# A change to a kernel

A Trainium2 kernel in raw Bass. Each change is traced through the code before it is run; then its result is given, and at the end why.

## The inputs

From the reference program:

~~~python
D_MODEL = 1024
BATCH = 1
SEQ = 256
DEPTH = 2
DEC_BATCH = 8
DEC_SEQ = 4
PAST_LEN = 2048
PAGE_SIZE = 128
MIX = D_MODEL
HEAD_DIM = 64
A_W = MIX // 4
B_W = (3 * MIX) // 8
C_W = MIX - A_W - B_W
A_DK = HEAD_DIM
A_DV = HEAD_DIM
A_HEADS = A_W // A_DV
B_BD = HEAD_DIM
B_BLOCKS = B_W // B_BD
C_DK = HEAD_DIM
C_DV = HEAD_DIM
C_HEADS = C_W // C_DV
LRU_C = 8.0
CONV_W = 4
CHUNK = 64
DN_CONV_CH = 2 * C_HEADS * C_DK + C_W
IN_SPLITS = (A_HEADS * A_DK, A_HEADS * A_DK, A_W, A_W, B_W, B_W,
             C_HEADS * C_DK, C_HEADS * C_DK, C_W, C_W, C_HEADS, C_HEADS)
N_IN = sum(IN_SPLITS)
PEER_HEADS = 8
PEER_DQ = 128
PEER_NKEYS = 128
PEER_TOPK = 16
PEER_N = PEER_NKEYS * PEER_NKEYS
PEER_BLOCK = 256
EPS = 1e-6
kernel_name = 'hymba_hgrn2_rglru_gdn_peer_step'
~~~

The reference program's inputs, by name, type and shape:

~~~text
x_prompt: float32 [1, 256, 1024]
x_sample: float32 [8, 4, 1024]
state_hgrn: float32 [2, 8, 4, 64, 64]
state_lru_h: float32 [2, 8, 384]
state_lru_conv: float32 [2, 8, 3, 384]
state_dn: float32 [2, 8, 6, 64, 64]
state_dn_conv: float32 [2, 8, 3, 1152]
c_prompt: float32 [1, 1024]
c_sample: float32 [8, 1024]
w_ada: float32 [2, 1024, 6144]
b_ada: float32 [2, 6144]
norm1_g: float32 [2, 1024]
norm2_g: float32 [2, 1024]
w_in: float32 [2, 1024, 3340]
lb_param: float32 [2, 256]
a_norm_g: float32 [2, 64]
lru_conv_w: float32 [2, 4, 384]
lru_conv_b: float32 [2, 384]
lru_wa: float32 [2, 6, 64, 64]
lru_ba: float32 [2, 384]
lru_wx: float32 [2, 6, 64, 64]
lru_bx: float32 [2, 384]
lru_L: float32 [2, 384]
dn_conv_w: float32 [2, 4, 1152]
dn_A_log: float32 [2, 6]
dn_dt_bias: float32 [2, 6]
dn_norm_g: float32 [2, 64]
w_out: float32 [2, 1024, 1024]
peer_wq: float32 [2, 1024, 1024]
peer_k1: float32 [2, 128, 64]
peer_k2: float32 [2, 128, 64]
peer_u: float32 [2, 16384, 1024]
peer_v: float32 [2, 16384, 1024]
final_norm_g: float32 [1024]
~~~

## The kernel

This version passes the check below. Parts that the changes do not touch are left out, as marked.

~~~python
from contextlib import ExitStack, contextmanager
import concourse.bass as bass
from concourse import mybir
F32 = mybir.dt.float32
BF16 = mybir.dt.bfloat16
F32R = mybir.dt.float32r
U32 = mybir.dt.uint32
ALU = mybir.AluOpType
ACT = mybir.ActivationFunctionType
AX = mybir.AxisListType.X
ds = bass.ds
P = 128
D = 1024
# ... lines 14 to 16 left out
NB, NS = 8, 4
NT = NP + NB * NS
EPS = 1e-6
HD = 64
CONV = 4
A_PAIRS, B_TILES, C_PAIRS = 2, 3, 3
# ... lines 23 to 34 left out
T_GATE1 = T_SCALE2 + KD
T_OUT = T_GATE1 + KD
# ... lines 37 to 57 left out
                  ("lb_on", 1), ("keys", NKEYS), ("lru_h", B_TILES * NB),
                  ("lru_conv", B_TILES * NB * (CONV - 1)), ("dn_conv", 9 * NB * (CONV - 1))):
    SMALL[_name] = (_at, _at + _n)
    _at += _n
SMALL_W = _at
# ... lines 63 to 69 stand in the diff
KEEP_W = 3 * P + 1
OUTS = {}
_at = 0
for _name, _n in (("p_h", B_TILES), ("s_h", B_TILES * NB), ("p_lc", B_TILES * 3), ("s_lc", B_TILES * NB * 3),
                  ("p_dc", 9 * 3), ("s_dc", 9 * NB * 3)):
# ... lines 75 to 89 left out
class Area:
    def __init__(self, tensor, at=0):
        self.tensor, self.at = tensor, at
    def take(self, *shape, dtype=None):
        n = 1
        for s in shape:
            n *= s
        ap = self.tensor[:, self.at:self.at + n]
        self.at += n
        assert self.at <= self.tensor.shape[1]
        if dtype is not None:
            ap = ap.bitcast(dtype)
        names = "abcd"[:len(shape)]
        if len(shape) > 1:
            ap = ap.rearrange(f"p ({' '.join(names)}) -> p {' '.join(names)}", **dict(zip(names, shape)))
        return ap
def spread(ap, axis, n):
    ap = ap.unsqueeze(axis)
    shape = list(ap.shape)
    shape[axis] = n
    return ap.broadcast_to(shape)
# ... lines 111 to 120 left out
class Memory:
    def __init__(self, nc, ctx):
# ... lines 123 to 138 left out
        self.iota = self.keep[:, 2 * P:3 * P]
        self.eps = self.keep[:, 3 * P:3 * P + 1]
# ... lines 141 to 148 left out
        self.qkv = a.take(9, NT)
        self.mixed = a.take(KD, NT)
# ... lines 151 to 172 left out
    def mix(self, name):
        return self.mixc[:, MIXC[name][0]:MIXC[name][1]]
# ... lines 175 to 182 left out
def load_tiles(eng, m, stream, l, first, end):
    for n in range(first, end):
# ... lines 185 to 187 left out
def load_many(eng, m, stream, l, first, end):
    turns = (end - first) // RING
    with eng.Fori(0, turns) as g:
        for j in range(RING):
            n = first + j
            eng.wait_ge(m.done[n % RING], g + n // RING)
            eng.dma_start(m.ring[:, n % RING, :], stream[l, g * RING + n, :, :]).then_inc(m.loaded[n % RING], 16)
    load_tiles(eng, m, stream, l, first + turns * RING, end)
def normalise(link, m):
    link(link.eng.reciprocal(m.rms[:, :], m.rms[:, :]))
    link(link.eng.tensor_tensor(m.h[:, :, :], m.x[:, :, :], spread(m.rms[:, :], 1, KD), ALU.mult))
def modulate(link, m, which, last=None):
# ... lines 200 to 204 left out
    link(v.tensor_tensor(hs, hs, spread(m.gain[:, which, :, 1:], 3, NS), ALU.mult))
    v.tensor_tensor(hs, hs, spread(m.mod[:, shift:shift + KD, 1:], 3, NS), ALU.add).then_inc(last, 1)
# ... lines 207 to 210 left out
def split_high(eng, m, s, first, g, j, half):
    t, q = first + j, 2 * j + half
# ... lines 213 to 215 left out
    eng.activation(m.parts[:, q % PARTS, 0, :], half_tile(m, t, half), ACT.Copy).then_inc(s["hi_ready"], 1)
def split_low(eng, m, s, first, g, j, half):
    t, q = first + j, 2 * j + half
    eng.wait_ge(s["hi_ready"], g * 2 * RING + (q + 1))
    eng.tensor_tensor(m.parts[:, q % PARTS, 1, :], half_tile(m, t, half), m.parts[:, q % PARTS, 0, :].bitcast(F32),
                      ALU.subtract).then_inc(m.done[t % RING] if half else s["lo_ready"], 1)
def wait_low(eng, m, s, first, g, j, half):
    t = first + j
# ... lines 224 to 227 left out
def each_tile(eng, first, end, body):
    assert first % RING == 0
    turns = end // RING
    with eng.Fori(first // RING, turns) as g:
# ... lines 232 to 235 left out
def split_product(pe, m, s, first, g, j, hr, out):
    for half in range(2):
        hi, lo = part(m, 2 * j + half, 0), part(m, 2 * j + half, 1)
        pe.wait_ge(s["hi_ready"], g * 2 * RING + (2 * j + half + 1))
        for k in range(KD // 2):
            kk = half * KD // 2 + k
            for side in range(2):
                pe.matmul(out, hi[:, k, :], hr[:, side, kk, :], start=(kk + side == 0), stop=False)
        wait_low(pe, m, s, first, g, j, half)
        for k in range(KD // 2):
# ... lines 246 to 257 stand in the diff
    return mm
def add_bias(link, m, first, end, psum):
    link(link.eng.tensor_tensor(m.mod[:, first * KD:end * KD, :],
                                psum[:, 0:(end - first) * KD * 9].rearrange("p (t c) -> p t c", c=9),
                                spread(m.par("b_ada")[:, first * KD:end * KD], 2, 1 + NB), ALU.add))
def norm_gain(link, m, which):
    scale = m.mod[:, (3 * which + 1) * KD:(3 * which + 2) * KD, :]
    link(link.eng.scalar_tensor_tensor(m.gain[:, which, :, :], scale, 1.0, spread(m.par(("norm1", "norm2")[which]), 2, 1 + NB),
# ... lines 266 to 278 left out
def project_block(nc, m, l, hr, stream, small_in, mixc_in, state_in):
    names = ("small_loaded mixc_loaded states_loaded squares_ready sums_ready root_ready mod_summed mod_ready "
             "h_ready step z_out pads_ready rows_out hi_ready lo_ready parts_used h_hi h_lo")
    with signals(nc, names) as s, nc.psum_tensor("ps_z", [P, 4, 512], F32) as ps_z, \
            nc.psum_tensor("ps_sum", [P, 512], F32) as ps_sum, nc.psum_tensor("ps_mod", [P, 512], F32) as ps_mod, \
            nc.Block() as block:
        tok_ps = ps_sum
        rows = Area(m.big, m.free).take(2, D)[0:9, :, :]
# ... lines 287 to 297 left out
        def _(act):
            act.activation(m.square[:, :, :], m.x[:, :, :], ACT.Square).then_inc(s["squares_ready"], 1)
            act.wait_ge(s["sums_ready"], 1)
            act.activation(m.rms[:, :], ps_sum[:, 0:NT], ACT.Sqrt, bias=m.eps, scale=1.0 / D).then_inc(s["root_ready"], 1)
            for c in range(EARLY_ADA):
                m.wait_done(act, (c + 1) * KD - 1)
                if c >= 2:
                    act.wait_ge(s["mod_summed"], c - 1)
                act.activation(rows[:, c % 2, :], ps_z[0:9, 2 * (c % 2):2 * (c % 2) + 2, :].rearrange("p a b -> p (a b)"),
                               ACT.Copy).then_inc(s["rows_out"], 1)
# ... lines 308 to 343 left out
        def _(v):
            link = Chain(v, s["step"])
            v.wait_ge(s["root_ready"], 1)
            normalise(link, m)
            v.wait_ge(s["small_loaded"], 16)
            v.wait_ge(s["mod_summed"], EARLY_ADA)
# ... lines 350 to 360 left out
        def _(pe):
# ... lines 362 to 364 left out
            mm.then_inc(s["sums_ready"], 1)
            def turn(c):
                pe.wait_ge(s["rows_out"], c + 1)
                turn_rows(pe, m, rows[:, c % 2, :], ps_mod[:, c * 9 * KD:]).then_inc(s["mod_summed"], 1)
            for c in range(EARLY_ADA):
                if c >= 2:
                    pe.wait_ge(s["rows_out"], c - 1)
                cond_rows(pe, m, T_ADA + c * KD, ps_z[0:9, 2 * (c % 2):2 * (c % 2) + 2, :])
# ... lines 373 to 382 left out
            pe.wait_ge(s["root_ready"], 1)
            w = m.tile(T_BETA)
            for t, (a, b) in enumerate(((0, 128), (128, 256), (256, 288))):
                for k in range(KD):
                    mm = pe.matmul(tok_ps[0:b - a, 12 * t:12 * t + 12], m.h[:, k, a:b], w[:, k, 0:12],
                                   start=(k == 0), stop=(k == KD - 1))
# ... lines 389 to 395 stand in the diff
        yb = f.take(B_TILES, XW)
        yc = f.take(9, XW)
        xcb = f.take(B_TILES, NT)
        rgate = f.take(B_TILES, NT)
        igate = f.take(B_TILES, NT)
# ... lines 401 to 404 left out
        hext = f.take(B_TILES, SW)
        sp_in = f.take(B_TILES + 3 * C_HEADS)
        sp_w = f.take(B_TILES + 3 * C_HEADS)
        sp_s = f.take(B_TILES + 3 * C_HEADS)
        sp_z = f.take(B_TILES + 3 * C_HEADS)
# ... lines 410 to 415 stand in the diff
        @block.sync
        def _(sp):
            load_many(sp, m, stream, l, T_SHIFT2 + RING, T_GATE1 + RING)
        @block.tensor
        def _(pe):
            cond_rows(pe, m, T_SHIFT2, ps[0:9, 6:8, :])
# ... lines 422 to 424 left out
            for g in range(2):
                for t in range(B_TILES):
                    n = g * B_TILES + t
                    mm = pe.matmul(ps[:, n, 0:NT], w[:, n * P:(n + 1) * P], xcb[:, t, :], start=True, stop=True)
            mm.then_inc(m.done[T_GATE % RING], 1)
            pe.wait_ge(s["rows_out"], 1)
# ... lines 431 to 442 stand in the diff
            act.activation(sp_w, sp_w, ACT.Exp, scale=-1.0)
            act.activation(alog, m.par("a_log"), ACT.Exp).then_inc(s["soft_exp"], 1)
            act.activation(m.beta[:, :, :], m.tok[:, :, 0:C_HEADS], ACT.Sigmoid)
            def rows_out(n, last):
                m.wait_done(act, last)
                act.activation(rows[:, n, :], ps[0:9, 6:8, :].rearrange("p a b -> p (a b)"), ACT.Copy).then_inc(s["rows_out"], 1)
            rows_out(0, T_GATE - 1)
            m.wait_done(act, T_GATE)
            for g, (dst, bias) in enumerate(((rgate, "ba"), (igate, "bx"))):
                for t in range(B_TILES):
                    i = act.activation(dst[:, t, :], ps[:, g * B_TILES + t, 0:NT], ACT.Sigmoid,
                                       bias=m.par(bias)[:, t:t + 1])
# ... lines 455 to 457 left out
            for t in range(B_TILES):
                act.activation(th[:, t, :], rgate[:, t, :], ACT.Tanh, scale=sp_in[:, t:t + 1])
            for t in range(B_TILES):
                i = act.activation(a[:, t, :], rgate[:, t, :], ACT.Exp, scale=sp_in[:, t:t + 1])
            i.then_inc(s["a_ready"], 1)
            act.wait_ge(s["conv_c"], 1)
            act.activation(m.qkv[:, :, 0:NP], yc[:, :, 0:NP], ACT.Silu)
            act.activation(batched(m.qkv[:, :, NP:NT]), ysamp(yc), ACT.Silu).then_inc(s["qkv_ready"], 1)
            act.wait_ge(s["qkv_ready"], 1)
            act.activation(sq[:, :, :], m.qkv[:, 0:6, :], ACT.Square).then_inc(s["qk_squares"], 1)
            rows_out(1, T_GATE1 - 1)
# ... lines 469 to 475 stand in the diff
            pool.memset(aext[:, :, NP:SW].rearrange("p k (b s) -> p k b s", b=NB)[:, :, :, 0:1], 0.0)
            pool.tensor_copy(bext[:, :, NP:SW].rearrange("p k (b s) -> p k b s", b=NB)[:, :, :, 0],
                             m.par("lru_h").rearrange("p (k b) -> p k b", k=B_TILES)).then_inc(s["resets_ready"], 1)
            for ext, pn, sn, n in ((m.xb, "p_lc", "s_lc", B_TILES), (m.xc, "p_dc", "s_dc", 9)):
                pool.tensor_copy(m.out(pn).rearrange("p (k c) -> p k c", k=n), ext[:, :, XP - 3:XP])
                i = pool.tensor_copy(m.out(sn).rearrange("p (k b c) -> p k b c", k=n, b=NB),
                                 ext[:, :, XP:XW].rearrange("p k (b s) -> p k b s", b=NB)[:, :, :, NS:NS + 3])
            i.then_inc(s["outs_ready"], 1)
            pool.wait_ge(s["outs_ready"], 1)
            pool.wait_ge(s["resets_ready"], 1)
        @block.vector
        def _(v):
            link = Chain(v, s["step"])
            def conv(y, ext, t, w, bias=None):
                if bias is None:
                    link(v.tensor_scalar(y[:, t, 0:YW], ext[:, t, 0:YW], w[:, 4 * t:4 * t + 1], None, ALU.mult))
                else:
                    link(v.tensor_scalar(y[:, t, 0:YW], ext[:, t, 0:YW], w[:, 4 * t:4 * t + 1], bias, ALU.mult, ALU.add))
# ... lines 494 to 498 left out
            link(v.tensor_tensor(sp_in[:, nsp:].rearrange("p (t h) -> p t h", t=3), m.tok[:, :, C_HEADS:],
                                 spread(m.par("dt_bias"), 1, 3), ALU.add))
# ... lines 501 to 509 left out
            link(v.reciprocal(sp_z, sp_z))
# ... lines 511 to 518 left out
            link(v.scalar_tensor_tensor(m.decay[:, :, :], sp_in[:, nsp:].rearrange("p (t h) -> p t h", t=3), -1.0,
                                        spread(alog, 1, 3), ALU.mult, ALU.mult))
# ... lines 521 to 525 left out
            v.wait_ge(s["resets_ready"], 1)
# ... lines 527 to 531 left out
            v.wait_ge(s["root_ready"], 1)
            link(v.tensor_tensor(bext[:, :, 0:NP], th[:, :, 0:NP], xcb[:, :, 0:NP], ALU.mult))
            link(v.tensor_tensor(bext[:, :, NP:SW].rearrange("p k (b s) -> p k b s", b=NB)[:, :, :, 1:],
                                 batched(th[:, :, NP:NT]), batched(xcb[:, :, NP:NT]), ALU.mult))
            link(v.tensor_tensor_scan(flat(hext), flat(aext), flat(bext), 0.0, ALU.mult, ALU.add))
            hs = hext[:, :, NP:SW].rearrange("p k (b s) -> p k b s", b=NB)
            link(v.tensor_tensor(m.mixed[:, 2:5, 0:NP], hext[:, :, 0:NP], m.zact[:, 8:11, 0:NP], ALU.mult))
            link(v.tensor_tensor(batched(m.mixed[:, 2:5, NP:NT]), hs[:, :, :, 1:], batched(m.zact[:, 8:11, NP:NT]), ALU.mult))
# ... lines 540 to 549 stand in the diff
def hgrn_block(nc, m, l):
    C = 8
    BLOCKS = NP // C
    TB = P // C
    TOK = ((0, P), (P, P), (NP, NB * NS))
    names = ("step pool_step lb_ready lb_out f_ready gates_ready qt_ready pairs_ready sums_ready kt_ready turned "
             "kt_out values_done vm_ready u_ready u_out scan_ready inter_ready products_ready")
    with signals(nc, names) as s, nc.psum_tensor("ps_sums", [P, 2, 2, 512], F32) as ps_sums, \
            nc.psum_tensor("ps_outer", [P, 4, 512], F32) as ps_outer, nc.Block() as block:
# ... lines 559 to 576 left out
        after = f.take(A_PAIRS, BLOCKS, HD)
        v = m.zact[:, 4:6, :]
        o = m.mixed[:, 0:2, :]
# ... lines 580 to 591 left out
        def _(act):
            act.wait_ge(s["lb_ready"], 1)
            act.activation(lb, lb, ACT.Sigmoid).then_inc(s["lb_out"], 1)
            for tt in range(3):
                n = TOK[tt][1]
                act.wait_ge(s["turned"], tt + 1)
                act.activation(flat(ktt[0:n, tt, :, :]), ps_outer[0:n, tt, 0:2 * P], ACT.Copy)
                act.activation(vtok[0:n, tt, :], ps_outer[0:n, tt, 2 * P:4 * P], ACT.Copy).then_inc(s["kt_out"], 1)
            act.wait_ge(s["scan_ready"], 4)
            act.activation(m.states[:, 0:A_PAIRS, 0, :], after[:, :, BLOCKS - 1, :], ACT.Copy)
        @block.gpsimd
        def _(pool):
# ... lines 604 to 618 left out
            pool.wait_ge(s["gates_ready"], 1)
            pool.tensor_tensor(qt[:, :, :], q[:, :, :], since[:, :, :], ALU.mult).then_inc(s["qt_ready"], 1)
            def mask_v(turn):
                if turn < 4:
                    tt, hb, n = turn // 2, turn % 2, P
                    mask = m.mix("block_rows")[:, hb * TB // 2:(hb + 1) * TB // 2]
                else:
                    tt, n, mask = 2, NB * NS, m.mix("batch_rows")[0:NB * NS, :]
                if turn >= 2:
                    pool.wait_ge(s["u_ready"], 2 * turn - 2)
                for h in range(4):
                    i = pool.tensor_tensor(vm[0:n, turn % 2, h, :, :],
                                         spread(vtok[0:n, tt, h * HD:(h + 1) * HD], 1, TB // 2),
                                         spread(mask[0:n], 2, HD), ALU.mult)
# ... lines 633 to 637 left out
        def _(pe):
            def distance(d):
                pe.wait_ge(s["products_ready"], d + 1)
                for sample in kinds(d):
                    w = A_PAIRS * (NB * (NS - d) if sample else BLOCKS * (C - d))
                    src = (pair_s if sample else pair_p)[:, d % 2, 0:w]
                    mm = pe.matmul(ps_sums[:, d % 2, int(sample), 0:w], m.mix("block_ones"), src, start=True, stop=True)
                mm.then_inc(s["sums_ready"], 1)
# ... lines 646 to 648 left out
            for tt, (t0, n) in enumerate(TOK):
# ... lines 650 to 653 left out
                mm.then_inc(s["turned"], 1)
            for d in range(2, C):
                distance(d)
            def inter(pair, r, t, n, state):
                rows = slice(r * HD, (r + 1) * HD)
                return pe.matmul(ps_sums[rows, 0, pair, t:t + n], state[rows], qt[rows, pair, t:t + n], start=True, stop=True)
            def read_states(turn):
                pe.wait_ge(s["scan_ready"], turn + 1)
                for b in range(turn * TB // 2 + 1, min((turn + 1) * TB // 2 + 1, BLOCKS)):
                    for pair in range(A_PAIRS):
                        for r in range(2):
                            mm = inter(pair, r, C * b, C, after[:, pair, b - 1, :])
                return mm
            for turn in range(4):
                tt = turn // 2
                pe.wait_ge(s["vm_ready"], turn + 1)
                for pair in range(A_PAIRS):
# ... lines 671 to 673 left out
                    for r in range(2):
                        rows = slice(r * HD, (r + 1) * HD)
                        mm = pe.matmul(ps_outer[rows, n % 4, :], ktt[:, tt, pair, rows],
# ... lines 677 to 690 left out
            for pair in range(A_PAIRS):
                for r in range(2):
                    rows = slice(r * HD, (r + 1) * HD)
                    mm = pe.matmul(ps_outer[rows, pair, :], ktt[0:NB * NS, 2, pair, rows], vm[0:NB * NS, 0, 2 * pair + r, :, :],
# ... lines 695 to 699 left out
        def _(ve):
            link = Chain(ve, s["step"])
# ... lines 702 to 724 left out
            def values(d):
                ve.wait_ge(s["sums_ready"], d + 1)
# ... lines 727 to 743 left out
            ve.tensor_tensor_scan(flat(since), flat(start0), flat(start1), 0.0, ALU.mult, ALU.add).then_inc(
                s["gates_ready"], 1)
# ... lines 746 to 750 left out
            for turn in range(4):
                ve.wait_ge(s["u_ready"], 2 * turn + 2)
                for j in range(TB // 2):
                    b = turn * TB // 2 + j
                    for pair in range(A_PAIRS):
                        new, add = after[:, pair, b, :], ps_outer[:, (2 * turn + pair) % 4, j * HD:(j + 1) * HD]
                        if b == 0:
                            i = ve.tensor_copy(new, add)
                        else:
                            i = ve.scalar_tensor_tensor(new, after[:, pair, b - 1, :],
# ... lines 761 to 772 left out
def flat(ap):
    return ap.rearrange("p a b -> p (a b)")
def delta_block(nc, m, l):
# ... lines 776 to 780 left out
    with signals(nc, names) as s, nc.psum_tensor("ps_1", [P, 1024], F32) as ps1, \
            nc.psum_tensor("ps_2", [P, 1024], F32) as ps2, nc.psum_tensor("ps_3", [P, 1024], F32) as ps3, \
            nc.psum_tensor("ps_4", [P, 1024], F32) as ps4, nc.Block() as block:
# ... lines 784 to 823 left out
        def _(pe):
            for g, (t0, n, tt) in enumerate(GROUPS):
# ... lines 826 to 840 left out
                for h in range(H):
                    k = head(m.qkv[:, 3:6, t0:t0 + n], h, n)
                    pe.matmul(at(ps3, h, P, n)[0:n], k, head(kb, h, n), start=True, stop=True)
                    mm = pe.matmul(at(ps4, h, P, n)[0:n], k, head(m.qkv[:, 0:3, t0:t0 + n], h, n), start=True, stop=True)
# ... lines 845 to 848 left out
            for g0 in ((0, 1), (2,)):
                for lv in range(levels(GROUPS[g0[0]][1])):
                    for b, g in enumerate(g0):
# ... lines 852 to 854 left out
                        if last_turn[b] is not None:
# ... lines 856 to 926 left out
        def _(act):
# ... lines 928 to 953 left out
            for g, (t0, n, tt) in enumerate(GROUPS):
# ... lines 955 to 961 left out
                i = act.activation(m.mixed[:, 5:8, t0:t0 + n],
# ... lines 963 to 966 left out
        def _(v):
            link = Chain(v, s["step"])
            for g, (t0, n, tt) in enumerate(GROUPS):
                neg = m.mix("neg") if n == P else m.mix("neg_s")
# ... lines 971 to 979 left out
                for r in range(2):
                    rows = slice(r * HD, (r + 1) * HD)
                    link(v.tensor_tensor(kb[rows, :, 0:n], m.qkv[rows, 3:6, t0:t0 + n], half(ps2, r, n), ALU.mult))
                    link(v.tensor_tensor(vb[g][rows, :, 0:n], m.qkv[rows, 6:9, t0:t0 + n], half(ps2, r, n), ALU.mult))
# ... lines 984 to 996 left out
                link(v.tensor_tensor(qe[g][:, :, 0:n], m.qkv[:, 0:3, t0:t0 + n], eg[g][:, :, 0:n], ALU.mult))
                v.wait_ge(s["glast_exp"], g + 1)
                v.tensor_tensor(kd[g][:, :, 0:n], m.qkv[:, 3:6, t0:t0 + n], gl[:, :, 0:n], ALU.mult).then_inc(s["kd_mul"], 1)
# ... lines 1000 to 1003 left out
                link(v.tensor_copy(tm[g][0:n, :, 0:n], spread(m.ident[0:n, 0:n], 1, H)))
                link(v.tensor_copy(um[g][0:n, :, 0:n], spread(m.ident[0:n, 0:n], 1, H)))
# ... lines 1006 to 1012 left out
            def mask(turn):
# ... lines 1014 to 1017 left out
                link(v.tensor_tensor(cm[0:n, b, :, 0:n], ntm[g][0:n, :, 0:n],
                                     spread(m.mix("levels")[0:n, lv * P:lv * P + n], 1, H), ALU.mult))
# ... lines 1020 to 1032 left out
            for q in range(C_PAIRS):
                link(v.tensor_tensor(nkm[:, q, :, :], spread(nke[2][:, q, 0:NB * NS], 1, NB),
                                     m.mix("batch_cols").rearrange("p (b t) -> p b t", b=NB), ALU.mult))
# ... lines 1036 to 1038 left out
            for g, (t0, n, tt) in enumerate(GROUPS):
# ... lines 1040 to 1047 left out
                else:
                    v.wait_ge(s["e_out"], g + 1)
                    for h in range(H):
                        link(v.tensor_tensor(emb[0:n, h, :, :], spread(em[0:n, h, :], 1, NB),
                                             spread(m.mix("batch_rows")[0:n, :], 2, HD), ALU.mult))
# ... lines 1053 to 1060 left out
def residual(link, m, which, psum, tmp):
    v, gate = link.eng, (3 * which + 2) * KD
    for k in range(KD):
        link(v.scalar_tensor_tensor(m.x[:, k, 0:NP], psum[:, k, 0:NP], m.mod[:, gate + k, 0:1], m.x[:, k, 0:NP],
                                    ALU.mult, ALU.add))
    link(v.tensor_tensor(batched(tmp), batched(psum[:, :, NP:NT]), spread(m.mod[:, gate:gate + KD, 1:], 3, NS), ALU.mult))
# ... lines 1067 to 1079 stand in the diff
            sp.dma_start(state_out[l, :, :], m.states.rearrange("p a b c -> p (a b c)")).then_inc(s["states_saved"], 16)
            load_tiles(sp, m, stream, l, T_GATE1 + RING, T_U + RING)
            sp.wait_ge(s["outs_saved"], 16)
            sp.wait_ge(s["states_saved"], 16)
        @block.scalar
        def _(act):
            def rows_out(last):
                m.wait_done(act, last)
                act.activation(rows, ps[0:9, 5:7, :].rearrange("p a b -> p (a b)"), ACT.Copy).then_inc(s["rows_out"], 1)
# ... lines 1089 to 1095 stand in the diff
            act.wait_ge(s["sums2"], 1)
            act.activation(m.rms[:, :], ps[:, 0, 0:NT], ACT.Sqrt, bias=m.eps, scale=1.0 / D).then_inc(s["root2"], 1)
            rows_out(T_QUERY - 1)
            act.wait_ge(s["h_ready"], 1)
            act.activation(hr[:, 0, :, :], m.h[:, :, :], ACT.Copy).then_inc(s["hi_ready"], 1)
            for h in range(HEADS):
                m.wait_done(act, T_QUERY + h)
                act.activation(m.query[:, h, :], ps[:, (h + 1) % 8, 0:NT], ACT.Copy).then_inc(s["query_out"], 1)
            act.wait_ge(s["query_out"], HEADS)
            act.wait_ge(s["hi_ready"], 1)
        @block.vector
# ... lines 1107 to 1117 stand in the diff
            add_bias(link, m, 2, 3, ps[:, 7, :])
            v.sem_inc(s["mod_read"], 1)
            m.wait_done(v, T_GATE2 - 1)
            residual(link, m, 0, ps, tmp)
            v.sem_inc(s["x_ready"], 1)
# ... lines 1123 to 1125 left out
            v.wait_ge(s["h_ready"], 1)
            v.wait_ge(s["rows_turned"], 2)
            add_bias(link, m, 5, 6, ps[:, 0, :])
            v.sem_inc(s["mod_read"], 1)
            v.wait_ge(s["hi_ready"], 1)
# ... lines 1131 to 1141 stand in the diff
            for n in range(KD):
                m.wait_tile(pe, T_OUT + n)
                if n == 7:
                    pe.wait_ge(s["mod_read"], 1)
                w = m.tile(T_OUT + n)
                for k in range(KD):
                    mm = pe.matmul(ps[:, n, 0:NT], w[:, k, :], m.mixed[:, k, :], start=(k == 0), stop=(k == KD - 1))
                mm.then_inc(m.done[(T_OUT + n) % RING], 1)
            pe.wait_ge(s["squares2"], 1)
            for k in range(KD):
                mm = pe.matmul(ps[:, 0, 0:NT], m.ones, m.square[:, k, :], start=(k == 0), stop=(k == KD - 1))
            mm.then_inc(s["sums2"], 1)
            cond_rows(pe, m, T_GATE2, ps[0:9, 5:7, :])
            pe.wait_ge(s["rows_out"], 2)
            turn_rows(pe, m, rows, ps[:, 0, :]).then_inc(s["rows_turned"], 1)
            pe.wait_ge(s["h_ready"], 1)
            for h in range(HEADS):
                m.wait_tile(pe, T_QUERY + h)
                if (h + 1) % 8 == 0:
                    pe.wait_ge(s["mod_read"], 2)
                w = m.tile(T_QUERY + h)
                for k in range(KD):
                    mm = pe.matmul(ps[:, (h + 1) % 8, 0:NT], w[:, k, :], m.h[:, k, :], start=(k == 0), stop=(k == KD - 1))
                mm.then_inc(m.done[(T_QUERY + h) % RING], 1)
def experts_block(nc, m, l, hr, stream):
# ... lines 1167 to 1170 left out
    names = "step score_ps score_out found act_out hi_ready lo_ready parts_used"
    with signals(nc, names) as s, nc.psum_tensor("ps_s", [P, 2048], F32) as ps_s, \
            nc.psum_tensor("ps_u", [P, RING, 512], F32) as ps_u, nc.Block() as block:
# ... lines 1174 to 1194 left out
        def _(act):
# ... lines 1196 to 1201 left out
            def gelu(g, j):
                act.wait_ge(s["parts_used"], g * 2 * RING + (2 * (j + 1) + PARTS))
                act.activation(m.act[:, ds(g * RING + j, 1), :].squeeze(1), ps_u[:, j, 0:NT],
# ... lines 1205 to 1230 left out
        def _(v):
            link = Chain(v, s["step"])
# ... lines 1233 to 1240 left out
            for tt in range(3):
# ... lines 1242 to 1247 left out
                link(v.tensor_tensor(c, spread(b[:, 0, :, :], 3, TOPK), spread(b[:, 1, :, :], 2, TOPK), ALU.add))
# ... lines 1249 to 1255 left out
                for side, op, arg in ((0, ALU.logical_shift_right, 4), (1, ALU.bitwise_and, 15)):
                    link(v.tensor_single_scalar(m.posp[r, :], m.pos[r, :], arg, op))
                    link(v.tensor_copy(m.posf[r, :], m.posp[r, :]))
                    link(v.tensor_tensor(m.hit[r, :, :], spread(m.posf[r, :], 2, TOPK), spread(m.iota[r, 0:TOPK], 1, HEADS * TOPK),
                                         ALU.is_equal))
                    keys = m.bestf[r, side * HEADS:(side + 1) * HEADS, :]
                    hit = m.hit[r, :, :].rearrange("p (h k) a -> p h k a", h=HEADS)
                    link(v.tensor_tensor(hit, hit, spread(keys, 2, TOPK), ALU.mult))
                    link(v.tensor_reduce(m.sel[r, side, tt, :], m.hit[r, :, :], AX, ALU.add))
                v.sem_inc(s["found"], 1)
def gates_block(nc, m, l):
    TT = 96
    GROUP = 4
# ... lines 1269 to 1275 stand in the diff
        e = m.sel[0:TT, 2, :, :].rearrange("p t (h k) -> p t h k", h=HEADS)
        total = m.rms[0:TT, 0:3 * HEADS].rearrange("p (t h) -> p t h", h=HEADS)
        first, second = onehot[:, 0, :, :, :], onehot[:, 1, :, :, :]
        @block.scalar
        def _(act):
            act.activation(m.sel[0:TT, 2, :, :], m.sel[0:TT, 2, :, :], ACT.Exp).then_inc(s["exp_ready"], 1)
            for kind in range(3):
                act.wait_ge(s["turned"], kind + 1)
                act.activation(selT[:, kind, :], ps_t[:, kind % 2, 0:NT], ACT.Copy).then_inc(s["turned_out"], 1)
            def group(i, g):
                q = i * SETS + (g + 1)
                act.wait_ge(s["distance_ready"], q)
                act.activation(second[:, g, :, :], second[:, g, :, :], ACT.Square).then_inc(s["square_ready"], 1)
                act.wait_ge(s["square_ready"], q)
                act.activation(second[:, g, :, :], second[:, g, :, :], ACT.Relu, bias=m.ones[:, 0:1], scale=-1.0).then_inc(
                    s["second_ready"], 1)
# ... lines 1292 to 1295 left out
        def _(pe):
            pe.sem_inc(s["gate_ps"], SETS)
            for kind in range(3):
                if kind == 2:
                    pe.wait_ge(s["turned_out"], 1)
                    pe.wait_ge(s["gates_ready"], 1)
                for tt in range(3):
                    mm = pe.transpose(ps_t[:, kind % 2, tt * TT:(tt + 1) * TT], m.sel[0:TT, kind, tt, :], m.ident[0:TT, 0:TT])
                mm.then_inc(s["turned"], 1)
            with pe.Fori(0, TURNS) as i:
                for g in range(SETS):
                    pe.wait_ge(s["weighted"], i * SETS + (g + 1))
                    pe.wait_ge(s["second_ready"], i * SETS + (g + 1))
                    for c in range(GROUP):
                        if c % 2 == 0:
                            pe.wait_ge(s["first_ready"], i * (TURN // 2) + (g * GROUP // 2 + c // 2 + 1))
                        mm = pe.matmul(ps_g[:, g, c, :], first[:, g, c, :], second[:, g, c, :], start=True, stop=True)
                    mm.then_inc(s["gate_ps"], 1)
        @block.gpsimd
        def _(pool):
            pool.wait_ge(s["turned_out"], 3)
            with pool.Fori(0, TURNS) as i:
                for g in range(SETS):
                    pool.wait_ge(s["gate_ps"], i * SETS + (g + 1))
# ... lines 1320 to 1325 stand in the diff
            v.wait_ge(s["exp_ready"], 1)
            link(v.tensor_reduce(total, e, AX, ALU.add))
            link(v.reciprocal(total, total))
            v.tensor_tensor(e, e, spread(total, 3, TOPK), ALU.mult).then_inc(s["gates_ready"], 1)
            v.wait_ge(s["turned_out"], 3)
            v.sem_inc(s["weighted"], SETS)
# ... lines 1332 to 1337 stand in the diff
                                        selT[:, 2, ds(i * TURN + t, 1)], ALU.is_equal, ALU.mult)
                    if c % 2:
                        o.then_inc(s["first_ready"], 1)
            def weigh(i, g):
                v.wait_ge(s["gate_ps"], i * SETS + (g + 1 + SETS))
                a = m.act[:, :, ds(i * TURN + g * GROUP, GROUP)]
                v.tensor_tensor(a, a, ps_g[:, g, :, :].rearrange("p t e -> p e t"), ALU.mult).then_inc(s["weighted"], 1)
# ... lines 1345 to 1353 left out
def combine_block(nc, m, l, stream):
    AHEAD = 3
    assert RING % AHEAD == 0 and PARTS == 3
    names = "step zeroed summed hi_ready lo_ready parts_used act_hi act_lo"
    with signals(nc, names) as s, nc.psum_tensor("ps_y", [P, 8, 512], F32) as ps, \
            nc.sbuf_tensor("act_parts", [P, AHEAD, 2, NT], F32R) as act_parts, \
            nc.sbuf_tensor("zeros", [P, NT], BF16) as zeros, \
            nc.sbuf_tensor("gated", [P, KD, NB * NS], F32) as tmp, nc.Block() as block:
        def column(g, j):
            return m.act[:, ds(g * RING + j, 1), :].squeeze(1)
# ... lines 1364 to 1367 left out
        def _(pe):
            pe.wait_ge(s["zeroed"], 1)
            for k in range(KD):
                pe.matmul(ps[:, k, 0:NT], zeros[:, 0:P], zeros[:, :], start=True, stop=False)
            def tile(g, j):
                pe.wait_ge(s["act_hi"], g * RING + (j + 1))
                for half in range(2):
                    hi, lo = part(m, 2 * j + half, 0), part(m, 2 * j + half, 1)
                    pe.wait_ge(s["hi_ready"], g * 2 * RING + (2 * j + half + 1))
                    for side in range(2):
                        if side and half == 0:
                            pe.wait_ge(s["act_lo"], g * RING + (j + 1))
                        for k in range(KD // 2):
                            pe.matmul(ps[:, half * KD // 2 + k, 0:NT], hi[:, k, :], act_parts[:, j % AHEAD, side, :],
                                      start=False, stop=False)
                    wait_low(pe, m, s, T_V, g, j, half)
                    for k in range(KD // 2):
                        mm = pe.matmul(ps[:, half * KD // 2 + k, 0:NT], lo[:, k, :], act_parts[:, j % AHEAD, 0, :],
# ... lines 1386 to 1388 left out
            for k in range(KD):
                mm = pe.matmul(ps[:, k, 0:NT], zeros[:, 0:P], zeros[:, :], start=False, stop=True)
# ... lines 1391 to 1408 left out
        def _(v):
            link = Chain(v, s["step"])
# ... lines 1411 to 1416 left out
            residual(link, m, 1, ps, tmp[:, :, :])
def final_block(nc, m, y_out):
    with signals(nc, "step squares_ready sums_ready root_ready y_ready saved") as s, \
            nc.psum_tensor("ps_f", [P, 512], F32) as ps, nc.Block() as block:
        @block.scalar
        def _(act):
            act.activation(m.square[:, :, :], m.x[:, :, :], ACT.Square).then_inc(s["squares_ready"], 1)
            act.wait_ge(s["sums_ready"], 1)
            act.activation(m.rms[:, :], ps[:, 0:NT], ACT.Sqrt, bias=m.eps, scale=1.0 / D).then_inc(s["root_ready"], 1)
        @block.tensor
        def _(pe):
            pe.wait_ge(s["squares_ready"], 1)
            for k in range(KD):
                mm = pe.matmul(ps[:, 0:NT], m.ones, m.square[:, k, :], start=(k == 0), stop=(k == KD - 1))
            mm.then_inc(s["sums_ready"], 1)
        @block.vector
        def _(v):
            link = Chain(v, s["step"])
            v.wait_ge(s["root_ready"], 1)
            link(v.reciprocal(m.rms[:, :], m.rms[:, :]))
# ... lines 1437 to 1464 left out
def host_layout(a):
    import numpy as np
    f = np.float32
    def cols(w):
        n = w.shape[2] // P
        return w.reshape(DEPTH, KD, P, n, P).transpose(0, 3, 2, 1, 4).reshape(DEPTH, n, P, D)
    stream = np.zeros((DEPTH, TILES, P, D), f)
    ada = a["w_ada"].reshape(DEPTH, KD, P, 6, D).transpose(0, 3, 1, 2, 4)
    stream[:, T_ADA:T_IN] = ada[:, :EARLY_ADA].reshape(DEPTH, -1, P, D)
    for first, which in ((T_SHIFT2, 3), (T_SCALE2, 4), (T_GATE1, 2), (T_GATE2, 5)):
        stream[:, first:first + KD] = ada[:, which]
    stream[:, T_IN:T_BETA] = cols(a["w_in"][:, :, :IN_TILES * P])[:, Z_ORDER]
    stream[:, T_BETA].reshape(DEPTH, P, KD, P)[:, :, :, :12] = \
        a["w_in"][:, :, IN_TILES * P:].reshape(DEPTH, KD, P, 12).transpose(0, 2, 1, 3)
    gate = stream[:, T_GATE].reshape(DEPTH, P, 8, P)
    for g, name in enumerate(("lru_wa", "lru_wx")):
        for t in range(B_TILES):
            for r in range(2):
                rows = slice(r * HD, (r + 1) * HD)
                gate[:, rows, g * B_TILES + t, rows] = a[name][:, 2 * t + r]
    stream[:, T_OUT:T_GATE2] = cols(a["w_out"])
    stream[:, T_QUERY:T_U] = cols(a["peer_wq"])
    stream[:, T_U:T_V] = a["peer_u"].reshape(DEPTH, NKEYS, NKEYS, KD, P).transpose(0, 2, 4, 3, 1).reshape(DEPTH, NKEYS, P, D)
    stream[:, T_V:] = a["peer_v"].reshape(DEPTH, NKEYS, NKEYS, D).transpose(0, 2, 1, 3)
    small = np.zeros((DEPTH, P, SMALL_W), f)
    def put(name, value):
        small[:, :, SMALL[name][0]:SMALL[name][1]] = value
    def feat(v):
        return v.reshape(DEPTH, -1, P).transpose(0, 2, 1)
# ... lines 1494 to 1496 left out
    put("lru_w", a["lru_conv_w"].reshape(DEPTH, CONV, B_TILES, P).transpose(0, 3, 2, 1).reshape(DEPTH, P, -1))
    put("lru_b", feat(a["lru_conv_b"]))
    put("dn_w", a["dn_conv_w"].reshape(DEPTH, CONV, 9, P).transpose(0, 3, 2, 1).reshape(DEPTH, P, -1))
# ... lines 1500 to 1502 left out
    put("a_norm", np.concatenate([a["a_norm_g"]] * 2, 1)[:, :, None])
    put("dn_norm", np.concatenate([a["dn_norm_g"]] * 2, 1)[:, :, None])
    put("a_log", a["dn_A_log"][:, None, :])
    put("dt_bias", a["dn_dt_bias"][:, None, :])
    put("final", a["final_norm_g"].reshape(KD, P).T[None])
    put("lb", np.concatenate([a["lb_param"][n].reshape(A_PAIRS, P).T for n in range(DEPTH)], 1)[None])
    put("lb_on", (np.arange(DEPTH) > 0).astype(f)[:, None, None])
    put("keys", np.concatenate([a["peer_k1"], a["peer_k2"]], 2).transpose(0, 2, 1))
    put("lru_h", a["state_lru_h"].reshape(DEPTH, NB, B_TILES, P).transpose(0, 3, 2, 1).reshape(DEPTH, P, -1))
    for name, key, n in (("lru_conv", "state_lru_conv", B_TILES), ("dn_conv", "state_dn_conv", 9)):
        put(name, a[key].reshape(DEPTH, NB, CONV - 1, n, P).transpose(0, 4, 3, 1, 2).reshape(DEPTH, P, -1))
    mixc = np.zeros((P, MIXC_W), f)
    def const(name, value):
        v = np.asarray(value, f)
        mixc[:v.shape[0], MIXC[name][0]:MIXC[name][1]] = v
    j, i = np.arange(P)[:, None], np.arange(P)[None, :]
    const("block_ones", j // HD == i // HD)
    const("levels", np.concatenate([(j >> (b + 1) == i >> (b + 1)) & ((j >> b) % 2 == 0) & ((i >> b) % 2 == 1)
                                    for b in range(7)], 1))
    same = (j // NS == i // NS) & (j <= i)
    const("tri", j <= i)
    const("tri_s", same[:32, :32])
    const("neg", np.where(j <= i, 0.0, -1e30))
    const("neg_s", np.where(same, 0.0, -1e30)[:32, :32])
# ... lines 1527 to 1532 stand in the diff
        return v.reshape(DEPTH, NB, n, 2, HD, HD).transpose(0, 3, 4, 2, 1, 5).reshape(DEPTH, P, -1)
    state = np.concatenate([heads(a["state_hgrn"], A_PAIRS), heads(a["state_dn"], C_PAIRS)], 2)
    x = np.concatenate([a["x_prompt"].reshape(NP, D), a["x_sample"].reshape(NB * NS, D)], 0)
    c = np.concatenate([a["c_prompt"], a["c_sample"]], 0)
    return {"stream": stream, "small": small, "mixc": mixc, "keep": keep, "state": np.ascontiguousarray(state),
            "x": np.ascontiguousarray(x.reshape(NT, KD, P).transpose(2, 1, 0)),
            "c": np.ascontiguousarray(c.reshape(1 + NB, KD, P).transpose(2, 1, 0))}
OUTPUTS = {"y": (P, KD, NT), "small_out": (DEPTH, P, OUTS_W), "state_out": (DEPTH, P, STATE_W)}
def host_outputs(r):
    import numpy as np
    y = r["y"].transpose(2, 1, 0).reshape(NT, D)
    so = {k: r["small_out"][:, :, a:b] for k, (a, b) in OUTS.items()}
    st = r["state_out"].reshape(DEPTH, 2, HD, A_PAIRS + C_PAIRS, 1 + NB, HD).transpose(0, 4, 3, 1, 2, 5)
    def heads(b0, b1, q0, q1):
        v = st[:, b0:b1, q0:q1]
        return np.ascontiguousarray(v.reshape(DEPTH, b1 - b0, 2 * (q1 - q0), HD, HD))
    def conv(v, n, nb):
        return np.ascontiguousarray(v.reshape(DEPTH, P, n, nb, 3).transpose(0, 3, 4, 2, 1).reshape(DEPTH, nb, 3, n * P))
    def vec(v, nb):
        return np.ascontiguousarray(v.reshape(DEPTH, P, B_TILES, nb).transpose(0, 3, 2, 1).reshape(DEPTH, nb, B_TILES * P))
    ap, cp = A_PAIRS, A_PAIRS + C_PAIRS
    return (np.ascontiguousarray(y[:NP].reshape(1, NP, D)), np.ascontiguousarray(y[NP:].reshape(NB, NS, D)),
# ... lines 1555 to 1557 left out
def kernel(**inputs):
    import numpy as np
    import concourse.bacc as bacc
    from concourse.bass_utils import run_bass_kernel_spmd
    arrays = host_layout({k: np.asarray(v) for k, v in inputs.items()})
# ... lines 1563 to 1568 left out
~~~

## The check

Each version is built for the chip and then run in the instruction-level simulator with its race detector on. The run must end, and the outputs must be finite and agree with the reference within bounds. A version can fail by a data race, a semaphore race, a deadlock, NaN or inf, wrong values, a read of memory that it has not written, or a refusal by the build. The simulator fills memory that was never written with NaN and refuses most reads of bytes that still belong to an earlier tile. The race detector takes semaphore waits and drains, with what follows from them, as order. Queue order serves between TensorE's matmuls and transposes, except in the row-tile case below; on another engine it does not order a compute instruction's write after an earlier compute instruction's read, whatever the distance. It also counts as data races, when nothing orders them, two engines on one PSUM bank and 32-partition quadrant, reads included; two matmuls from different row tiles of one tiling mode into one bank and quadrant; and two Pool instructions in which different Q7 cores both read or both write the same 16 partitions, the cores being counted from each operand's start partition. A wait on an engine's compute instruction covers its earlier compute instructions. Most reads of SBUF or PSUM bytes last written under another tensor's name are refused, padding included.

## Change 1, to the kernel above

~~~diff
--- before.py
+++ after.py
@@ -63,7 +63,8 @@
 MIXC = {}
 _at = 0
 for _name, _n in (("block_ones", P), ("levels", 7 * P), ("tri", P), ("tri_s", 32), ("neg", P), ("neg_s", 32),
-                  ("batch_cols", NB * 32), ("batch_rows", NB), ("block_rows", P // 8)):
+                  ("batch_cols", NB * 32), ("batch_rows", NB), ("block_rows", P // 8),
+                  ("to_heads", 6 * 12), ("from_heads", 6 * P)):
     MIXC[_name] = (_at, _at + _n)
     _at += _n
 MIXC_W = _at
@@ -246,12 +247,22 @@
             kk = half * KD // 2 + k
             mm = pe.matmul(out, lo[:, k, :], hr[:, 0, kk, :], start=False, stop=(kk == KD - 1))
         mm.then_inc(s["parts_used"], 1)
-def cond_rows(pe, m, first, out):
+def head_sums(pe, m, squares, tiles, out):
+    for n in range(tiles):
+        mm = pe.matmul(out[0:12], m.mix("to_heads")[:, 12 * n:12 * n + 12], squares[:, n, :], start=(n == 0), stop=(n == tiles - 1))
+    return mm
+def spread_heads(pe, m, rows, tiles, out):
+    for n in range(tiles):
+        mm = pe.matmul(out[:, n, 0:NT], m.mix("from_heads")[0:12, n * P:(n + 1) * P], rows, start=True, stop=True)
+    return mm
+def cond_rows(pe, m, first, out, after=None):
     for k in range(KD):
         m.wait_tile(pe, first + k)
         for half in range(2):
             mm = pe.matmul(out[:, half, :], m.cond[:, k, :], half_tile(m, first + k, half), start=(k == 0), stop=(k == KD - 1))
         mm.then_inc(m.done[(first + k) % RING], 1)
+        if after is not None:
+            after(k)
 def turn_rows(pe, m, rows, out):
     for k in range(KD):
         mm = pe.transpose(out[:, 9 * k:9 * k + 9], rows[:, k * P:(k + 1) * P], m.ident[0:9, 0:9])
@@ -389,7 +400,7 @@
             mm.then_inc(m.done[T_BETA % RING], 1)
 def local_block(nc, m, l, stream):
     names = ("step act_step conv_b conv_c xb_ready gates_out soft_in soft_exp decay_ready a_ready root_in root_ready "
-             "qkv_ready qk_squares qk_sums qk_root tail resets_ready outs_ready rows_out mod_summed")
+             "qkv_ready qk_inverse qk_spread qk_squares qk_sums qk_root tail resets_ready outs_ready rows_out mod_summed")
     with signals(nc, names) as s, nc.psum_tensor("ps_q", [P, 8, 512], F32) as ps, \
             nc.sbuf_tensor("row_buffer", [P, 2, D], F32) as row_buffer, nc.Block() as block:
         f = Area(m.big, m.free)
@@ -410,6 +421,7 @@
         sp_p = f.take(B_TILES + 3 * C_HEADS)
         alog = f.take(C_HEADS)
         sq = f.take(6, NT)
+        norms = f.take(NT)[0:12, :]
         rows = row_buffer[0:9, :, :]
         def ysamp(y):
             return y[:, :, XP:XW].rearrange("p k (b s) -> p k b s", b=NB)[:, :, :, 0:NS]
@@ -431,12 +443,12 @@
             cond_rows(pe, m, T_SCALE2, ps[0:9, 6:8, :])
             pe.wait_ge(s["qk_squares"], 1)
             pe.wait_ge(s["gates_out"], 2)
-            for n in range(6):
-                mm = pe.matmul(ps[:, n, 0:NT], m.mix("block_ones"), sq[:, n, :], start=True, stop=True)
-            mm.then_inc(s["qk_sums"], 1)
             pe.wait_ge(s["rows_out"], 2)
+            head_sums(pe, m, sq, 6, ps[:, 7, 0:NT]).then_inc(s["qk_sums"], 1)
             turn_rows(pe, m, rows[:, 0, :], ps[:, 6, :])
             turn_rows(pe, m, rows[:, 1, :], ps[:, 6, 9 * KD:]).then_inc(s["mod_summed"], 1)
+            pe.wait_ge(s["qk_inverse"], 1)
+            spread_heads(pe, m, norms, 6, ps).then_inc(s["qk_spread"], 1)
         @block.scalar
         def _(act):
             act.wait_ge(s["soft_in"], 1)
@@ -469,7 +481,7 @@
             act.wait_ge(s["root_in"], 1)
             act.activation(th[:, :, :], th[:, :, :], ACT.Sqrt, scale=-1.0).then_inc(s["root_ready"], 1)
             act.wait_ge(s["qk_sums"], 1)
-            act.activation(sq[:, :, :], ps[:, 0:6, 0:NT], ACT.Sqrt, bias=m.eps).then_inc(s["qk_root"], 1)
+            act.activation(norms, ps[0:12, 7, 0:NT], ACT.Sqrt, bias=m.eps[0:12]).then_inc(s["qk_root"], 1)
         @block.gpsimd
         def _(pool):
             pool.memset(aext[:, :, 0:1], 0.0)
@@ -540,10 +552,10 @@
             link(v.tensor_copy(m.out("p_h"), hext[:, :, NP - 1]))
             link(v.tensor_copy(m.out("s_h").rearrange("p (k b) -> p k b", k=B_TILES), hs[:, :, :, NS]))
             v.wait_ge(s["qk_root"], 1)
-            link(v.reciprocal(sq[:, :, :], sq[:, :, :]))
-            link(v.scalar_tensor_tensor(flat(m.qkv[:, 0:3, :]), flat(m.qkv[:, 0:3, :]), HD ** -0.5, flat(sq[:, 0:3, :]),
-                                        ALU.mult, ALU.mult))
-            link(v.tensor_tensor(m.qkv[:, 3:6, :], m.qkv[:, 3:6, :], sq[:, 3:6, :], ALU.mult))
+            v.reciprocal(norms, norms).then_inc(s["qk_inverse"], 1)
+            v.wait_ge(s["qk_spread"], 1)
+            link(v.scalar_tensor_tensor(m.qkv[:, 0:3, :], m.qkv[:, 0:3, :], HD ** -0.5, ps[:, 0:3, 0:NT], ALU.mult, ALU.mult))
+            link(v.tensor_tensor(m.qkv[:, 3:6, :], m.qkv[:, 3:6, :], ps[:, 3:6, 0:NT], ALU.mult))
             v.wait_ge(s["mod_summed"], 1)
             add_bias(link, m, 3, 5, ps[:, 6, :])
             norm_gain(link, m, 1)
@@ -1067,13 +1079,14 @@
     link(v.tensor_tensor(m.x[:, :, NP:NT], m.x[:, :, NP:NT], tmp, ALU.add))
 def output_block(nc, m, l, hr, stream, small_out, state_out):
     names = ("step squares_ready sums_ready root_ready normed summed x_ready squares2 sums2 root2 h_ready query_out "
-             "outs_saved states_saved hi_ready rows_out rows_turned mod_read")
+             "outs_saved states_saved hi_ready rows_out rows_turned mod_read inverse_ready spread_ready")
     tiles = (0, 1, 5, 6, 7)
     with signals(nc, names) as s, nc.psum_tensor("ps_w", [P, 8, 512], F32) as ps, nc.Block() as block:
         f = Area(m.big, m.free)
         sq = f.take(5, NT)
         tmp = f.take(KD, NB * NS)
         rows = f.take(D)[0:9, :]
+        norms = f.take(NT)[0:12, :]
         @block.sync
         def _(sp):
             sp.dma_start(small_out[l, :, :], m.outs[:, :]).then_inc(s["outs_saved"], 16)
@@ -1089,7 +1102,7 @@
             act.activation(sq[:, 0:2, :], m.mixed[:, 0:2, :], ACT.Square)
             act.activation(sq[:, 2:5, :], m.mixed[:, 5:8, :], ACT.Square).then_inc(s["squares_ready"], 1)
             act.wait_ge(s["sums_ready"], 1)
-            act.activation(sq[:, :, :], ps[:, 0:5, 0:NT], ACT.Sqrt, bias=m.eps, scale=1.0 / HD).then_inc(s["root_ready"], 1)
+            act.activation(norms, ps[0:12, 7, 0:NT], ACT.Sqrt, bias=m.eps[0:12], scale=1.0 / HD).then_inc(s["root_ready"], 1)
             rows_out(T_OUT - 1)
             act.wait_ge(s["x_ready"], 1)
             act.activation(m.square[:, :, :], m.x[:, :, :], ACT.Square).then_inc(s["squares2"], 1)
@@ -1107,11 +1120,12 @@
         def _(v):
             link = Chain(v, s["step"])
             v.wait_ge(s["root_ready"], 1)
-            link(v.reciprocal(sq[:, :, :], sq[:, :, :]))
+            v.reciprocal(norms, norms).then_inc(s["inverse_ready"], 1)
+            v.wait_ge(s["spread_ready"], 1)
             for n, t in enumerate(tiles):
                 g = m.par("a_norm") if t < 2 else m.par("dn_norm")
                 gate = m.zact[:, 6 + t, :] if t < 2 else m.zact[:, 11 + t - 5, :]
-                link(v.scalar_tensor_tensor(m.mixed[:, t, :], m.mixed[:, t, :], g, sq[:, n, :], ALU.mult, ALU.mult))
+                link(v.scalar_tensor_tensor(m.mixed[:, t, :], m.mixed[:, t, :], g, ps[:, n, 0:NT], ALU.mult, ALU.mult))
                 link(v.tensor_tensor(m.mixed[:, t, :], m.mixed[:, t, :], gate, ALU.mult))
             v.sem_inc(s["normed"], 1)
             v.wait_ge(s["rows_turned"], 1)
@@ -1131,11 +1145,13 @@
             link(v.tensor_tensor(hr[:, 1, :, :], m.h[:, :, :], hr[:, 0, :, :].bitcast(F32), ALU.subtract))
         @block.tensor
         def _(pe):
+            def inverse_spread(k):
+                if k == 2:
+                    pe.wait_ge(s["inverse_ready"], 1)
+                    spread_heads(pe, m, norms, 5, ps).then_inc(s["spread_ready"], 1)
             pe.wait_ge(s["squares_ready"], 1)
-            for n in range(5):
-                mm = pe.matmul(ps[:, n, 0:NT], m.mix("block_ones"), sq[:, n, :], start=True, stop=True)
-            mm.then_inc(s["sums_ready"], 1)
-            cond_rows(pe, m, T_GATE1, ps[0:9, 5:7, :])
+            head_sums(pe, m, sq, 5, ps[:, 7, 0:NT]).then_inc(s["sums_ready"], 1)
+            cond_rows(pe, m, T_GATE1, ps[0:9, 5:7, :], inverse_spread)
             pe.wait_ge(s["rows_out"], 1)
             turn_rows(pe, m, rows, ps[:, 7, :]).then_inc(s["rows_turned"], 1)
             pe.wait_ge(s["normed"], 1)
@@ -1269,7 +1285,8 @@
     TURN = 12
     SETS = TURN // GROUP
     TURNS = NT // TURN
-    names = "step exp_ready gates_ready turned turned_out first_ready distance_ready square_ready second_ready gate_ps weighted"
+    SHARED = 1
+    names = "step exp_ready gates_ready turned turned_out first_ready hit_ready distance_ready square_ready second_ready gate_ps weighted"
     with signals(nc, names) as s, nc.sbuf_tensor("selT", [P, 3, NT], F32) as selT, \
             nc.sbuf_tensor("onehot", [P, 2, SETS, GROUP, P], F32) as onehot, nc.psum_tensor("ps_t", [P, 2, 512], F32) as ps_t, \
             nc.psum_tensor("ps_g", [P, SETS, GROUP, P], F32) as ps_g, nc.Block() as block:
@@ -1320,6 +1337,11 @@
                     pool.tensor_tensor(second[:, g, :, :], spread(m.iota, 1, GROUP),
                                        spread(selT[:, 1, ds(i * TURN + g * GROUP, GROUP)], 2, P),
                                        ALU.subtract).then_inc(s["distance_ready"], 1)
+                    if g == SHARED:
+                        pool.wait_ge(s["hit_ready"], i + 1)
+                        pool.tensor_tensor(first[:, g, :, :], first[:, g, :, :],
+                                           spread(selT[:, 2, ds(i * TURN + g * GROUP, GROUP)], 2, P),
+                                           ALU.mult).then_inc(s["first_ready"], GROUP // 2)
         @block.vector
         def _(v):
             link = Chain(v, s["step"])
@@ -1332,6 +1354,11 @@
             def onehots(i, g):
                 set_ = g % SETS
                 v.wait_ge(s["gate_ps"], i * SETS + (g + 1))
+                if g == SHARED:
+                    v.tensor_tensor(first[:, g, :, :], spread(m.iota, 1, GROUP),
+                                    spread(selT[:, 0, ds(i * TURN + g * GROUP, GROUP)], 2, P),
+                                    ALU.is_equal).then_inc(s["hit_ready"], 1)
+                    return
                 for c in range(GROUP):
                     t = g * GROUP + c
                     o = v.tensor_scalar(first[:, set_, c, :], m.iota, selT[:, 0, ds(i * TURN + t, 1)],
@@ -1527,6 +1554,10 @@
     const("block_rows", j // 8 == np.arange(P // 8)[None, :])
     tok = np.arange(NB * NS) // NS
     const("batch_cols", np.tile((np.arange(NB)[:, None] == tok[None, :]).reshape(1, -1), (P, 1)))
+    tile_head = 2 * np.arange(6)[None, :] + np.arange(P)[:, None] // HD
+    to_heads = tile_head[:, :, None] == np.arange(12)[None, None, :]
+    const("to_heads", to_heads.reshape(P, -1))
+    const("from_heads", to_heads.transpose(2, 1, 0).reshape(12, -1))
     const("batch_rows", tok[:, None] == np.arange(NB)[None, :])
     keep = np.concatenate([np.eye(P), np.ones((P, P)), np.tile(np.arange(P), (P, 1)), np.full((P, 1), EPS)], 1).astype(f)
     def heads(v, n):
~~~

### Trace

1. Hunks in order.
- MIXC gains `to_heads` (72 columns) and `from_heads` (768 columns).
- New helpers `head_sums` and `spread_heads`; `cond_rows` gains an `after` hook.
- `local_block` names gain `qk_inverse`, `qk_spread`.
- `norms` is taken from `m.big`, 288 floats, partitions 0 to 11.
- Local PE: sums go to bank 7, the spread to banks 0 to 5.
- Local ACT: Sqrt of 12 rows into `norms`.
- Local DVE: reciprocal of `norms`, products read from PSUM.
- `output_block`: two names, `norms`, Sqrt from bank 7, DVE reads banks 0 to 4, PE spread inside `cond_rows` at k = 2.
- `gates_block`: `SHARED = 1`, `hit_ready`; Pool takes the multiply of set 1 and increments `first_ready` by 2; DVE does one wide `is_equal` for that set.
- `host_layout`: the two constants.

2. Host constants. `tile_head` is [128, 6] with value 2n + p // 64. The comparison gives [128, 6, 12], reshaped to [128, 72]. Columns 12n to 12n+11 select heads 2n and 2n+1, as `head_sums` slices them. The transpose (2, 1, 0) gives [12, 6, 128], reshaped to [12, 768], sliced by `n * P`. Both widths match MIXC. The rest of each row is zero from `np.zeros`. The `m.mixc` load is in left-out lines, but `block_ones` was read from the same buffer in the same blocks.

3. Are the values right? With 5 tiles, rows 10 and 11 of the sum come from zero columns, so they are 0, the root is sqrt(EPS) = 1e-3 and the reciprocal 1000, finite. For n < 5 `from_heads` has zeros there. The scale 1/HD and the bias stay as before. Local: sqrt(sum + EPS), then the reciprocal, the same formula. Each spread output copies exactly one row. The arithmetic holds.

4. Local banks and waits. Is bank 7 free for `head_sums`? ACT read it in `rows_out(1, ...)`, and PE now has `pe.wait_ge(s["rows_out"], 2)` before the sums. `turn_rows` then writes bank 6 while ACT reads bank 7, a different bank. `spread_heads` writes banks 0 to 5, which ACT read as gates, behind `gates_out` 2. DVE reads them after `qk_spread`. Bank 6 is read after `mod_summed`. No bank and quadrant is shared at one time.

5. Local chain as a cycle? PE `qk_sums` needs `rows_out` 2; ACT gives that before it waits `root_in`; DVE gives `root_in` ahead of its `qk_root` wait. Then `qk_root`, `qk_inverse`, `qk_spread` follow singly. The reciprocal is outside `link`, but PE waits for `qk_inverse` before its product and DVE waits for `qk_spread` before going on, so the order carries through. The chain advances.

6. Operand legality. The stationary operand is 12 partitions from 0 and the moving one [12, 288] from 0; M is 128, N is 288, below 512 columns. `m.eps[0:12]` matches the 12 output partitions. The DVE products take one tensor from PSUM, which the Trainium skill's PSUM page permits (at most one). The `norms` space depends on `m.big` and `m.free`, whose sizes are left out.

7. Output block. `head_sums` fills bank 7; ACT reads it, then `rows_out(T_OUT - 1)`. `cond_rows` accumulates in banks 5 and 6; at k = 2 the spread writes banks 0 to 4 with `start=True`. Does that clear the open groups? The skill's PSUM page says a `first_mm` clears only the bank that holds its output, so banks 5 and 6 keep their bits. `turn_rows` into bank 7 follows `rows_out` 1, which ACT issues after its Sqrt. Output products overwrite banks 0 to 4 after `normed`, which DVE signals after its linked reads. `inverse_ready` depends only on `sums_ready` and `root_ready`, given before the k loop. This block closes.

8. Gates: the count on `first_ready`. TURN 12, GROUP 4, SETS 3, TURNS 24. PE waits `i * 6 + (g * 2 + c // 2 + 1)`: in turn 0, set 0 waits 1 and 2, set 1 waits 3 and 4, set 2 waits 5 and 6. Totals per turn: DVE gives 2 for set 0 and 2 for set 2, Pool gives 2 for set 1, so 6. Totals agree in turn 0, in turn 12 (72 to 78) and in turn 23 (138 to 144).

9. Does the count identify which set is ready? Before, one engine incremented in queue order, so value 4 meant sets 0 and 1 done. Now two engines increment. Trip 0: `gate_ps` starts at 3, so DVE `onehots(0, 0)`, `(0, 1)` and `(0, 2)`, waiting 1, 2, 3, are not held by that semaphore. DVE finishes set 0 (value 2), writes the hits for set 1 and increments `hit_ready`, and goes on to set 2 without waiting for Pool's product, incrementing `first_ready` to 3 and 4. Pool may still be multiplying `first[:, 1]`, or be in its subtract. PE's wait for 3 and 4 in set 1 is then met by set 2's increments.

10. Is there another guard for set 1? PE also waits `second_ready` ≥ 2. ACT gives it from `distance_ready` 2, which the Pool subtract of set 1 raises before the Pool multiply of set 1. So it says nothing about the multiply. `weighted` starts at 3 and concerns the previous turn. PE can read `first[:, 1, c, :]` while Pool writes it.

11. Could the DVE order shut this? The calls of `onehots` and `weigh` are in left-out lines. Only if `weigh(i, 1)` stood ahead of `onehots(i, 2)` would set 2's increments come after PE's set 1. The three buffered sets, `set_ = g % SETS` and the prefilled `gate_ps` show one-hots built ahead of the products. With a lead of one, `onehots(i, 2)` still precedes `weigh(i, 1)` and the confusion remains. If `onehots` is called with g = 4, the test `g == SHARED` misses it and Pool's `hit_ready` wait for 2 would hang, but only from turn 1.

12. The other new accesses there. DVE's `is_equal` into set 1 waits for `gate_ps`, so PE has left that buffer from the turn before; Pool's in-place product waits for `hit_ready` i + 1, incremented once per turn. Shapes are all [128, 4, 128]. The remaining `first_ready` waits reach set 2's 5 and 6 only with Pool's two, and the opposite mix is possible too.

13. Weighing. The norm rewrite is ordered and right as printed. The fault is `first_ready`, raised by two engines with no order between Pool's +2 for set 1 and DVE's for set 2. A wait for 3 or 4 can be met by either, first in turn 0; the read of `first[:, 1]` racing Pool is its consequence. The forecast is a semaphore race, with a data race next and a hang behind it.

Verdict before the run: it fails with a semaphore race (chance of passing: 6 in 100).

### Result

The version failed with a semaphore race.

~~~text
SemaphoreRace: DVE (I-5934) increments semaphore 237:first_ready from 4 to 5 and is not ordered after PE (I-5799)'s wait for it >= 3, which can be met by Pool (I-5857) (incremented it to 4) and also by this update: on hardware the wait may pass after either.
~~~

## Trying a fix

Step 9 found this. The message's PE wait for `first_ready` >= 3 is set 1's first at `i` = 0; Pool's +2 reaches 4, and DVE's unordered set 2 update takes 4 to 5. Pool's product needs its own semaphore, with DVE's count reduced to four per turn.

~~~diff
--- before.py
+++ after.py
@@ -1287,5 +1287,5 @@
     TURNS = NT // TURN
     SHARED = 1
-    names = "step exp_ready gates_ready turned turned_out first_ready hit_ready distance_ready square_ready second_ready gate_ps weighted"
+    names = "step exp_ready gates_ready turned turned_out first_ready hit_ready shared_ready distance_ready square_ready second_ready gate_ps weighted"
     with signals(nc, names) as s, nc.sbuf_tensor("selT", [P, 3, NT], F32) as selT, \
             nc.sbuf_tensor("onehot", [P, 2, SETS, GROUP, P], F32) as onehot, nc.psum_tensor("ps_t", [P, 2, 512], F32) as ps_t, \
@@ -1325,6 +1325,9 @@
                     pe.wait_ge(s["second_ready"], i * SETS + (g + 1))
                     for c in range(GROUP):
-                        if c % 2 == 0:
-                            pe.wait_ge(s["first_ready"], i * (TURN // 2) + (g * GROUP // 2 + c // 2 + 1))
+                        if g == SHARED:
+                            if c == 0:
+                                pe.wait_ge(s["shared_ready"], i + 1)
+                        elif c % 2 == 0:
+                            pe.wait_ge(s["first_ready"], i * (TURN // 2 - GROUP // 2) + ((g - int(g > SHARED)) * GROUP // 2 + c // 2 + 1))
                         mm = pe.matmul(ps_g[:, g, c, :], first[:, g, c, :], second[:, g, c, :], start=True, stop=True)
                     mm.then_inc(s["gate_ps"], 1)
@@ -1342,5 +1345,5 @@
                         pool.tensor_tensor(first[:, g, :, :], first[:, g, :, :],
                                            spread(selT[:, 2, ds(i * TURN + g * GROUP, GROUP)], 2, P),
-                                           ALU.mult).then_inc(s["first_ready"], GROUP // 2)
+                                           ALU.mult).then_inc(s["shared_ready"], 1)
         @block.vector
         def _(v):
~~~

Each counter now has one writer. `first_ready` rises by 4 per turn: set 0 waits for 1 and 2, set 2 for 3 and 4, plus 4 * `i`. `shared_ready` guards Pool's whole product, and `gate_ps` orders the next rewrite behind PE. One more semaphore should fit, since `local_block` names more. The left-out calls of `onehots` remain the main risk: a call with `g` at 4 would miss `SHARED`. A pass is likely. Chance of passing: 86 in 100.

The patched version passed the check.

The run confirms that, once Pool's product signals `shared_ready`, the two producers no longer meet at one wait; the patched version was not run on a chip. It cures the fault and adds no order beyond PE's wait for that product. Pool's share of the work, the wide `is_equal` and the overlap with set 2 all stay. The forecast's call with `g` at 4 was a guess at left-out lines, and the pass does not print those calls. The norm hunks passed only together with the rest, so none is proven alone.

## Why change 1 failed

The deciding rule is the one the message applies: an increment that could meet a wait in place of one that the wait counted must be ordered after the wait, or after the increments that the wait counted. Set 2's increment on the DVE was ordered after neither PE's wait for 3 nor Pool's product. Before the change, the printed increments of `first_ready` were all the DVE's, so queue order tied each count to its set.

A chip could be harmed too: PE could multiply unweighted or half-written one-hots. The Trainium skill's architecture page says that engines run in parallel and synchronise only through semaphores. The wrong values themselves were not run.

The trace in hindsight. The forecast was right. Step 9 decided it, with step 10 ruling out `second_ready` and `weighted` as guards; a recount of the waits 3 and 4, the 6 per turn, and the ranges 72 to 78 and 138 to 144 agrees. Step 11 rested on left-out lines for the order of `onehots` and `weigh`; the message, which finds the DVE's increment unordered after PE's wait, settles that order against the kernel. The conditional hang for a call with g = 4, ranked last in step 13, did not occur in the patched version, which keeps `if g == SHARED:`. The norm rewrite of steps 2 to 7 stays in the patched version. The data race on `first[:, 1]` in step 13 was not reported by a run.

To carry over. When part of a counted series of increments moves to a second engine, check whether the other engine's later increments can reach the consumer's threshold first; if so, order those increments after the wait or after the increments that it is meant to count, or give each producer its own semaphore.
